# A change to a kernel

A Trainium2 kernel in raw Bass. Each change is traced through the code before it is run; then its result is given, and at the end why.

## The inputs

From the reference program:

~~~python
D_MODEL = 1024
BATCH = 1
SEQ = 256
DEPTH = 2
ATTN_GROUPS = ((128, 1), (512, 4), (2048, 16))
N_GROUPS = 3
ATTN_HEADS = 8
ATTN_HEAD_DIM = 128
ATTN_WIDTH = ATTN_HEADS * ATTN_HEAD_DIM
RET_HEADS = 4
RET_KEY_DIM = 256
RET_VAL_DIM = 512
RET_QK_WIDTH = RET_HEADS * RET_KEY_DIM
RET_V_WIDTH = RET_HEADS * RET_VAL_DIM
RET_CHUNK = 128
ROPE_BASE = 10000.0
D_FF = 2816
CONV_WIDTH = 3
PLE_DIM = 256
MAX_POS_OFFSET = 4096
IN_SIZES = (N_GROUPS * 3 * ATTN_WIDTH, RET_QK_WIDTH, RET_QK_WIDTH, RET_V_WIDTH, RET_V_WIDTH, D_MODEL, D_MODEL)
N_IN = sum(IN_SIZES)
DN_ALPHA = (2 * DEPTH) ** 0.25
DN_BETA = (8 * DEPTH) ** -0.25
LN_EPS = 1e-5
GN_EPS = 1e-6
kernel_name = 'hybrid_dilated_attn_retention_convffn_deepnorm'
_drawn_inputs = setup_inputs
def setup_inputs(seed: int = 0) -> dict:
    key = jax.random.key(seed)
    ks = jax.random.split(key, 20)
    f32 = jnp.float32
    def nrm(k, shape, scale):
        return jax.random.normal(k, shape, f32) * scale
    x = nrm(ks[0], (BATCH, SEQ, D_MODEL), 1.0)
    p = nrm(ks[1], (DEPTH, BATCH, SEQ, PLE_DIM), 1.0)
    offset = jax.random.randint(ks[2], (BATCH, 1), 0, MAX_POS_OFFSET, dtype=jnp.int32)
    positions = offset + jnp.arange(SEQ, dtype=jnp.int32)[None, :]
    w_in = nrm(ks[3], (DEPTH, D_MODEL, N_IN), D_MODEL ** -0.5)
    w_attn_proj = nrm(ks[4], (DEPTH, ATTN_WIDTH, D_MODEL), ATTN_WIDTH ** -0.5)
    w_ret_proj = nrm(ks[5], (DEPTH, RET_V_WIDTH, D_MODEL), RET_V_WIDTH ** -0.5)
    ret_gn_g = 1.0 + nrm(ks[6], (DEPTH, RET_V_WIDTH), 0.02)
    ret_gn_b = nrm(ks[7], (DEPTH, RET_V_WIDTH), 0.02)
    w_out = nrm(ks[8], (DEPTH, D_MODEL, D_MODEL), D_MODEL ** -0.5 * DN_BETA)
    ln1_g = 1.0 + nrm(ks[9], (DEPTH, D_MODEL), 0.02)
    ln1_b = nrm(ks[10], (DEPTH, D_MODEL), 0.02)
    w_up = nrm(ks[11], (DEPTH, D_MODEL, 2 * D_FF), D_MODEL ** -0.5)
    conv_w = nrm(ks[12], (DEPTH, CONV_WIDTH, 2 * D_FF), CONV_WIDTH ** -0.5)
    conv_b = nrm(ks[13], (DEPTH, 2 * D_FF), 0.02)
    w_down = nrm(ks[14], (DEPTH, D_FF, D_MODEL), D_FF ** -0.5 * DN_BETA)
    w_ple_gate = nrm(ks[15], (DEPTH, D_MODEL, D_MODEL), D_MODEL ** -0.5)
    w_ple_proj = nrm(ks[16], (DEPTH, PLE_DIM, D_MODEL), PLE_DIM ** -0.5 * DN_BETA)
    ln2_g = 1.0 + nrm(ks[17], (DEPTH, D_MODEL), 0.02)
    ln2_b = nrm(ks[18], (DEPTH, D_MODEL), 0.02)
    return {'x': x, 'p': p, 'positions': positions, 'w_in': w_in, 'w_attn_proj': w_attn_proj, 'w_ret_proj': w_ret_proj, 'ret_gn_g': ret_gn_g, 'ret_gn_b': ret_gn_b, 'w_out': w_out, 'ln1_g': ln1_g, 'ln1_b': ln1_b, 'w_up': w_up, 'conv_w': conv_w, 'conv_b': conv_b, 'w_down': w_down, 'w_ple_gate': w_ple_gate, 'w_ple_proj': w_ple_proj, 'ln2_g': ln2_g, 'ln2_b': ln2_b}
def setup_inputs(seed=0):
    import zlib
    import numpy as np
    out = dict(_drawn_inputs(seed))
    spreads = {}
    factors = {'ret_gn_g': 8.0, 'ret_gn_b': 8.0, 'conv_b': 6.12}
    for name, (base, spread) in spreads.items():
        noise = np.random.default_rng([zlib.crc32(name.encode()), seed]).standard_normal(out[name].shape)
        drawn = base * np.exp(spread * noise) if base else spread * noise
        out[name] = __import__('jax').numpy.asarray(drawn.astype(out[name].dtype))
    for name, factor in factors.items():
        out[name] = (out[name] * factor).astype(out[name].dtype)
    return out
~~~

## The kernel

This version passes the check below. Parts that the changes do not touch are left out, as marked.

~~~python
from contextlib import ExitStack
import concourse.bass as bass
import numpy as np
from concourse import mybir
F32 = mybir.dt.float32
F32R = mybir.dt.float32r
I32 = mybir.dt.int32
ACT = mybir.ActivationFunctionType
ALU = mybir.AluOpType
AX = mybir.AxisListType
P = 128
D = 1024
# ... lines 13 to 15 left out
KT = D // P
# ... lines 17 to 19 left out
RH = 4
# ... lines 21 to 29 left out
CH = 256
CE = KT * CH
RING = 3
RQ0 = NG * 3 * D
RK0, RV0, RG0 = RQ0 + D, RQ0 + 2 * D, RQ0 + 4 * D
GA0, GR0 = RQ0 + 6 * D, RQ0 + 7 * D
# ... lines 36 to 57 left out
CC_DEC = CC_MASK + TT * 512
CC_ID = CC_DEC + RH * 256
CC_FREQ = CC_ID + P
NCC = CC_FREQ + 1
# ... lines 62 to 67 left out
def program(nc, x, xT, positions, w_in, w_attn_proj, w_ret_proj, w_out, w_up, w_down,
            w_ple_gate, ple_operands, ln_rows, feature_params, constants, out):
    ctx = ExitStack()
    with ctx:
        def sb(name, shape, dt=F32):
            return ctx.enter_context(nc.sbuf_tensor(name, shape, dt))
        def sem(name):
            return ctx.enter_context(nc.semaphore(name))
        raw = sb("raw", [P, RING, CE])
        w_hi = sb("w_hi", [P, RING, CE], F32R)
        w_lo = sb("w_lo", [P, RING, CE], F32R)
        X = sb("X", [P, TT, D])
# ... lines 80 to 84 left out
        const = sb("const", [P, NCC])
# ... lines 86 to 120 left out
        ln_gb = view(0, (2, D))
        Y = view(2048, (TT, D))
        ple = view(4096, (TT, D))
# ... lines 124 to 132 left out
        last_raw = view(6144, (CE,))
        mask = const[:, CC_MASK:CC_DEC].rearrange("p (t k) -> p t k", t=TT)
        decay = const[:, CC_DEC:CC_ID].rearrange("p (h k) -> p h k", h=RH)
        ident = const[:, CC_ID:CC_ID + P]
# ... lines 137 to 139 left out
        rs_gn = stat[:, 18:20]
        st_ln = stat[:, 20:44].rearrange("p (t s) -> p t s", t=TT)
        mv_ln = stat[:, 44:48].rearrange("p (t s) -> p t s", t=TT)
        ve_ln = stat[:, 48:50]
        rs_ln = stat[:, 50:52]
        neg_max = stat[:, 52:54]
        row_sum = stat[:, 54:56]
        row_inv = stat[:, 56:58]
        row_max = stat[:, 58:60]
        half_neg = stat[:, 60:62]
        pair = [ctx.enter_context(nc.psum_tensor(f"bank{i}", [P, 2, 512], F32)) for i in range(2)]
# ... lines 151 to 157 stand in the diff
        merge_low, sig_ready, up_low, up_centre = (sem(n) for n in ("merge_low", "sig_ready", "up_low", "up_centre"))
        bank_read = [sem(f"bank_read{i}") for i in range(4)]
        ident_in, angle_in, const_in, feat_in, rows_in, stored = (sem(n) for n in (
            "ident_in", "angle_in", "const_in", "feat_in", "rows_in", "stored"))
        x_in = [sem(f"x_in{t}") for t in range(TT)]
        angle_step, rotary_ready = sem("angle_step"), sem("rotary_ready")
        exponent_set, zeros_set, hpad_zeroed = sem("exponent_set"), sem("zeros_set"), sem("hpad_zeroed")
        xT_hi_ready, xT_lo_ready = sem("xT_hi_ready"), sem("xT_lo_ready")
        scores_done, scores_masked, row_max_ready, neg_max_ready = (sem(n) for n in (
            "scores_done", "scores_masked", "row_max_ready", "neg_max_ready"))
        exp_done, inv_ready, prob_ready = sem("exp_done"), sem("inv_ready"), sem("prob_ready")
        probT_done, probT_copied, pv_done = sem("probT_done"), sem("probT_copied"), sem("pv_done")
        attn_hi_ready, attn_lo_ready = sem("attn_hi_ready"), sem("attn_lo_ready")
        mix_low, rope_products, roped_ready = sem("mix_low"), sem("rope_products"), sem("roped_ready")
        rv_hi_ready = sem("rv_hi_ready")
        ret_scores_done, decayed_ready, ret_av_done = sem("ret_scores_done"), sem("decayed_ready"), sem("ret_av_done")
        decayed_hi_ready, decayed_lo_ready = sem("decayed_hi_ready"), sem("decayed_lo_ready")
        gn_stats, gn_mean_var, gn_var_eps, gn_rstd, ret_y_ready = (sem(n) for n in (
            "gn_stats", "gn_mean_var", "gn_var_eps", "gn_rstd", "ret_y_ready"))
        ret_yT_done, ret_affine, ret_gated = sem("ret_yT_done"), sem("ret_affine"), sem("ret_gated")
        ret_hi_ready, ret_lo_ready = sem("ret_hi_ready"), sem("ret_lo_ready")
        mid_ready, mid_hi_ready, mid_lo_ready = sem("mid_ready"), sem("mid_hi_ready"), sem("mid_lo_ready")
        acc_part_done = sem("acc_part_done")
        ln_sum, ln_stats, ln_mean_var, ln_var_eps, ln_rstd, ln_by_g = (sem(n) for n in (
            "ln_sum", "ln_stats", "ln_mean_var", "ln_var_eps", "ln_rstd", "ln_by_g"))
        x_rows, lnT_done = sem("x_rows"), sem("lnT_done")
        last_loaded, last_hi_ready, last_lo_ready = sem("last_loaded"), sem("last_hi_ready"), sem("last_lo_ready")
        residual_ready = sem("residual_ready")
        ple_ready, products_ready = sem("ple_ready"), sem("products_ready")
        conv_first, conv_ready, gelu_ready = sem("conv_first"), sem("conv_ready"), sem("gelu_ready")
# ... lines 188 to 201 left out
        def _(sp):
            def load(l, g, c, src, width=CE):
                s = slot(l, c)
                dst = raw[:, s, 0:width]
                if len(src.shape) == 3:
                    dst = dst.rearrange("p (k n) -> p k n", k=src.shape[1])
                sp.wait_ge(lo_ready, g + c + 1)
                sp.dma_start(dst, src).then_inc(raw_loaded[s], 16)
            def part(w, l, k0, nk, n0, n):
                v = w.rearrange("l (k p) n -> l p k n", p=P)
                return v[l:l + 1, :, bass.ds(k0, nk), bass.ds(n0, n)].rearrange("l p k n -> (l p) k n")
            def rows(l, r):
                sp.dma_start(ln_gb, ln_rows[l:l + 1, 2 * r * D:2 * (r + 1) * D].rearrange("l n -> (l n)")
                             .partition_broadcast(P).rearrange("p (r n) -> p r n", r=2)).then_inc(rows_in, 16)
            def x_tile(t):
                sp.dma_start(X[:, t, :], x[t * P:(t + 1) * P, :]).then_inc(x_in[t], 16)
            def mixer_loads(l, j, c_from):
                rv, v0, v12, g01 = VALUES
                cols = [None] * C_MIX
                for u in range(2):
                    cols[rv + u] = j * RV + RV0 + u * CH
                    cols[v12 + u] = j * CH + (3 * (u + 1 if slot(l, v12) < RING - 1 else 2 - u) + 2) * D
                    cols[g01[u]] = j * RV + RG0 + u * CH
                cols[v0] = j * CH + 2 * D
                for i in range(6):
                    cols[3 + i] = j * CH + (3 * (i // 2) + i % 2) * D
                cols[9] = j * CH + RQ0
# ... lines 229 to 238 stand in the diff
            x_tile(1)
# ... lines 240 to 246 stand in the diff
                    sp.dma_start(const[:, 0:CC_ID], constants[:, 0:CC_ID]).then_inc(const_in, 16)
                    for i in range(DEPTH):
                        sp.dma_start(feat[:, i, :], feature_params[i, :, :]).then_inc(feat_in, 16)
                    mixer_loads(0, 0, 5)
                else:
                    mixer_loads(l, 0, 0)
                for j in range(1, NJ):
                    mixer_loads(l, j, 0)
                g = L0 + C_MERGE
                load(l, g, 0, part(w_in, l, 0, KT, GA0, CH))
                load(l, g, 1, part(w_in, l, 0, KT, GR0, CH))
                load(l, g, 2, part(w_ret_proj, l, 0, KT, 0, CH))
                load(l, g, 3, part(w_ret_proj, l, KT, KT, 0, CH))
                load(l, g, 4, part(w_attn_proj, l, 0, KT, 0, CH))
                for j in range(NJ - 2):
                    g = L0 + C_MERGE + j * 6
                    load(l, g, 5, part(w_in, l, 0, KT, j * CH + GA0 + CH, CH))
                    load(l, g, 6, part(w_out, l, j * 2, 2, 0, D))
                    load(l, g, 7, part(w_in, l, 0, KT, j * CH + GR0 + CH, CH))
                    load(l, g, 8, part(w_ret_proj, l, 0, KT, j * CH + CH, CH))
                    load(l, g, 9, part(w_ret_proj, l, KT, KT, j * CH + CH, CH))
                    load(l, g, 10, part(w_attn_proj, l, 0, KT, j * CH + CH, CH))
                g = L0
                load(l, g, C_PLE - 7, part(w_in, l, 0, KT, GA0 + (NJ - 1) * CH, CH))
                load(l, g, C_PLE - 6, part(w_in, l, 0, KT, GR0 + (NJ - 1) * CH, CH))
                sp.wait_ge(ret_lo_ready, (l + 1) * NJ)
                sp.wait_ge(attn_lo_ready, (l + 1) * 2 * NJ + 2)
                rows(l, 0)
                load(l, g, C_PLE - 5, part(w_ret_proj, l, 0, KT, (NJ - 1) * CH, CH))
                load(l, g, C_PLE - 4, part(w_ret_proj, l, KT, KT, (NJ - 1) * CH, CH))
                load(l, g, C_PLE - 3, part(w_attn_proj, l, 0, KT, (NJ - 1) * CH, CH))
                load(l, g, C_PLE - 2, part(w_out, l, 2 * NJ - 4, 2, 0, D))
                load(l, g, C_PLE - 1, part(w_out, l, 2 * NJ - 2, 2, 0, D))
                for u in range(2):
                    load(l, g, C_PLE + u, ple_operands[l:l + 1, u, :, :].rearrange("l p n -> (l p) n"), CE_PLE)
                for j in range(NJ):
                    load(l, g, C_PLE + 2 + j, part(w_ple_gate, l, 0, KT, j * CH, CH))
                sp.wait_ge(chunk_done, L0 + C_PLE + RING)
                sp.dma_start(last_raw.rearrange("p (k n) -> p k n", k=2), part(w_down, l, 2 * NF - 2, 2, 0, D))\
                  .then_inc(last_loaded, 16)
                load(l, g, C_MLP, part(w_up, l, 0, KT, 0, CH))
                load(l, g, C_MLP + 1, part(w_up, l, 0, KT, D_FF, CH))
                with sp.Fori(0, NF - 3) as i:
                    g = sp.snap(L0 + C_MLP + i * 3)
                    load(l, g, 2, part(w_up, l, 0, KT, i * CH + CH, CH))
                    load(l, g, 3, part(w_up, l, 0, KT, i * CH + D_FF + CH, CH))
                    load(l, g, 4, part(w_down, l, i * 2, 2, 0, D))
                g = L0
                sp.wait_ge(x_rows, 4 * (2 * l + 1))
                rows(l, 1)
                for i in (NF - 2, NF - 1):
                    load(l, g, TAIL + 2 * (i - NF + 2), part(w_up, l, 0, KT, i * CH, CH))
                    load(l, g, TAIL + 2 * (i - NF + 2) + 1, part(w_up, l, 0, KT, i * CH + D_FF, CH))
                for i in range(2):
                    load(l, g, TAIL + 4 + i, part(w_down, l, 2 * (NF - 3 + i), 2, 0, D))
            for t in range(TT):
                for h in range(2):
                    v = slice(h * 512, (h + 1) * 512)
                    sp.wait_ge(x_rows, 4 * (2 * DEPTH - 1) + 2 * t + h + 1)
                    sp.dma_start(out[t * P:(t + 1) * P, v], X[:, t, v]).then_inc(stored, 16)
            sp.wait_ge(stored, 16 * 2 * TT)
        @block.scalar
        def _(act):
            def value(e):
                return e if isinstance(e, int) else act.snap(e)
            def to_hi(l, g, r, c):
                s = slot(l, c)
                act.wait_ge(raw_loaded[s], r + 16 * ((c + l * (C_LAYER % RING)) // RING + 1))
                act.wait_ge(chunk_done, g + c + 1)
                nc.scalar.activation(w_hi[:, s, :], raw[:, s, :], ACT.Copy).then_inc(hi_ready, 1)
            def copy_out(g, c, b, dst, scale=1.0, func=ACT.Copy):
# ... lines 318 to 322 left out
            def x_high(m, t):
                for h in range(2):
                    act.wait_ge(lnT_done, m * 4 + 2 * t + h + 1)
                    nc.scalar.activation(xT_hi[:, 4 * h:4 * h + 4, t * P:(t + 1) * P],
                                         acc[2 * t + h][:, :].rearrange("p (k t) -> p k t", k=4),
                                         ACT.Copy).then_inc(xT_hi_ready, 1)
            def copy_probT(a, n):
                act.wait_ge(probT_done, n)
                for t in range(TT):
                    ins = nc.scalar.activation(probT[:, a, t, :], acc[t][:, :], ACT.Copy)
                ins.then_inc(probT_copied, 1)
            def finish_ret(l, j, done, src):
# ... lines 335 to 344 left out
                nc.scalar.activation(ret_hi[:, j * 4:j * 4 + 4, :], ret_t, ACT.Copy).then_inc(ret_hi_ready, 1)
            def finish_attn(j, done):
                for a in range(2):
                    act.wait_ge(pv_done, done * 2 - 1 + a)
                    nc.scalar.activation(attn_hi[:, j * 2 + a, :].rearrange("p (m r) -> p r m", r=2),
                                         acc[a][:, 0:SEQ].rearrange("p (r m) -> p r m", r=2),
                                         ACT.Copy).then_inc(attn_hi_ready, 1)
            def mid_high(n, slot=0):
                act.wait_ge(mid_ready, n)
                nc.scalar.activation(mid_hi[:, slot, :, :], mid, ACT.Copy).then_inc(mid_hi_ready, 1)
            def mixer(l, j):
# ... lines 356 to 368 left out
                def retention_scores():
                    copy_probT(0, it2 + 1)
                    act.wait_ge(decayed_ready, it + 1)
                    nc.scalar.activation(decayed_hi, decayed, ACT.Copy).then_inc(decayed_hi_ready, 1)
                for c in range(C_MIX):
                    if j or c:
                        to_hi(l, g, r, c + 2)
# ... lines 376 to 383 left out
                    if c in (rv, rv + 1):
                        t = c - rv
                        if one_by_one:
                            act.wait_ge(chunk_done, g + c + 1 + RING)
                            nc.scalar.activation(rv_hi[:, :, t * CH:(t + 1) * CH],
                                                 bank[c][:, :].rearrange("p (t n) -> p t n", t=TT),
                                                 ACT.Copy).then_inc(rv_hi_ready, 1)
                        else:
# ... lines 392 to 395 left out
                            nc.scalar.activation(rv_hi[:, t, :], bank[bank_of(c)][:, :], ACT.Copy).then_inc(rv_hi_ready, 1)
                    if c == v0:
                        copy_out(g, c, bank_of(c), att_v0[:, it % 2, :, :])
                    if c in range(3, 11):
                        act.wait_ge(chunk_done, g + c + 1 + RING)
                        nc.scalar.activation(qk[:, c - 3, :, :] if c < 9 else roped[:, c - 9, :, :],
                                             pair[pair_of(c)][:, :, SEQ:2 * SEQ], ACT.Copy,
# ... lines 403 to 405 left out
                    if c in (v12, v12 + 1):
                        t = c - v12
                        if t == 0:
                            act.wait_ge(tile_done, tiles + 1 + (not one_by_one))
                        else:
                            act.wait_ge(chunk_done, g + c + 1 + RING)
                        nc.scalar.activation(att_v12[:, :, t, :], bank[bank_of(c)][:, :].rearrange("p (g n) -> p g n", g=2),
                                             ACT.Copy).then_inc(bank_read[bank_of(c)], 1)
                    if c == 14:
                        exp(1)
                    for u in range(2):
                        if c == g01[u]:
# ... lines 418 to 432 stand in the diff
                R0 = l * R_LAYER
                n2 = 2 * l
                mixer(l, 0)
                for j in range(1, NJ):
                    mixer(l, j)
                def gate_low(c, j, u):
                    act.wait_ge(chunk_done, L0 + c + 1 + RING)
                    nc.scalar.activation(gate_sum[:, u, :, :], pair[u][:, :, SEQ:2 * SEQ], ACT.Copy).then_inc(merge_low, 1)
                def gate_sigmoid(j, u):
                    act.wait_ge(bank_read[2 * u], l * USES[2 * u] + U_MERGE[2 * u] + 2 * j + 2)
                    nc.scalar.activation(sig[:, u, :].rearrange("p (a b) -> p a b", a=2), gate_sum[:, u, :, :],
                                         ACT.Sigmoid).then_inc(sig_ready, 1)
                def product_low(c, j, u):
                    act.wait_ge(chunk_done, L0 + c + 1 + RING)
                    nc.scalar.activation(prod_sum[:, u, :, :], pair[u][:, :, SEQ:2 * SEQ], ACT.Copy).then_inc(merge_low, 1)
                nm = l * (NJ + NF)
                c0 = C_MERGE
                for c in range(5):
                    to_hi(l, L0, R0, c0 + c + 2)
# ... lines 452 to 467 left out
                for j in range(1, NJ - 1):
                    c0 = C_MERGE + (j - 1) * 6
                    for c in range(5, 11):
                        to_hi(l, L0, R0, c0 + c + 2)
# ... lines 472 to 485 left out
                for c in range(C_PLE - 7, C_PLE - 2):
                    to_hi(l, L0, R0, c + 2)
# ... lines 488 to 497 left out
                to_hi(l, L0, R0, C_PLE)
                to_hi(l, L0, R0, C_PLE + 1)
                to_hi(l, L0, R0, C_PLE + 2)
                x_high(n2 + 1, 0)
                for u in range(2):
                    act.wait_ge(chunk_done, L0 + C_PLE + u + 1 + RING)
                    for t in range(TT):
                        nc.scalar.activation(ple[:, t, u * 512:(u + 1) * 512], bank[2 * u + t][:, :],
                                             ACT.Copy).then_inc(bank_read[2 * u + t], 1)
                    if u == 0:
                        to_hi(l, L0, R0, C_PLE + 3)
                x_high(n2 + 1, 1)
                to_hi(l, L0, R0, C_PLE + 4)
                for j in range(NJ):
                    to_hi(l, L0, R0, C_PLE + 5 + j) if j < 2 else None
# ... lines 513 to 515 left out
                    if j == 2:
                        act.wait_ge(last_loaded, 16 * (l + 1))
                        nc.scalar.activation(last_hi, last_raw, ACT.Copy).then_inc(last_hi_ready, 1)
                        to_hi(l, L0 + C_MLP, R0 + 16 * C_MLP // RING, 1)
                def take_low(g, c, half, n):
                    act.wait_ge(chunk_done, g + c + 1 + RING)
                    act.wait_ge(mid_ready, n)
                    nc.scalar.activation(hpad[:, 2 * half:2 * half + 2, 2:2 + SEQ], pair[half][:, :, SEQ:2 * SEQ],
                                         ACT.Copy).then_inc(up_low, 1)
# ... lines 525 to 534 left out
                def take_whole(g, c, half, n, i):
# ... lines 536 to 539 left out
                    nc.scalar.activation(hpad[:, 2 * half:2 * half + 2, 2:2 + SEQ], src, ACT.Copy)\
# ... lines 541 to 547 left out
                to_hi(l, g, r, 2)
                take_low(g, 0, 0, nm)
                take_centre(0, 0)
                to_hi(l, g, r, 3)
# ... lines 552 to 554 left out
                def steady(g, r, i, first=False):
                    n = value(nm + i + 1)
                    if not first:
                        to_hi(l, g, r, 3)
                    to_hi(l, g, r, 4)
                    mid_high(n)
                    take_low(g, 2, 0, n)
                    to_hi(l, g, r, 5)
# ... lines 563 to 572 left out
                to_hi(l, L0, R0, TAIL + 1)
                to_hi(l, L0, R0, TAIL + 2)
                mid_high(n)
                take_low(L0, TAIL, 0, n)
                to_hi(l, L0, R0, TAIL + 3)
# ... lines 578 to 581 left out
                to_hi(l, L0, R0, TAIL + 4)
                mid_high(n + 1, slot=1)
                take_low(L0, TAIL + 2, 0, n + 1)
                to_hi(l, L0, R0, TAIL + 5)
# ... lines 586 to 588 left out
                if l < DEPTH - 1:
                    to_hi(l + 1, L0 + C_LAYER, R0 + R_LAYER, 0)
                mid_high(n + 2, slot=2)
                if l < DEPTH - 1:
                    g = L0 + C_LAYER
                    r = R0 + R_LAYER
                    to_hi(l + 1, g, r, 1)
                    to_hi(l + 1, g, r, 2)
                    x_high(n2 + 2, 0)
                    x_high(n2 + 2, 1)
        @block.vector
        def _(dve):
            def value(e):
                return e if isinstance(e, int) else dve.snap(e)
            def to_lo(l, g, c):
                dve.wait_ge(hi_ready, g + c + 1)
                s = slot(l, c)
                nc.vector.tensor_tensor(w_lo[:, s, :], raw[:, s, :], w_hi[:, s, :].bitcast(F32),
                                        ALU.subtract).then_inc(lo_ready, 1)
            def count_side_lo(n):
                dve.wait_ge(side_lo_ready, n)
                nc.vector.memset(stat[:, 76:77], 0.0).then_inc(lo_ready, 1)
            def mid_low(n, slot):
                dve.wait_ge(mid_hi_ready, n)
                nc.vector.tensor_tensor(mid_lo[:, slot, :, :], mid, mid_hi[:, slot, :, :].bitcast(F32),
                                        ALU.subtract).then_inc(mid_lo_ready, 1)
            def summed(n, q):
                t, h = q // 2, q % 2
                v = (slice(None), t, slice(h * 512, (h + 1) * 512))
# ... lines 618 to 636 left out
            def rows(n, t):
                dve.wait_ge(rows_in, 16 * (n + 1))
                for h in range(2):
                    v = (slice(None), t, slice(h * 512, (h + 1) * 512))
                    nc.vector.scalar_tensor_tensor(out=Y[v], in0=Y[v], scalar=mv_ln[:, t, 0:1],
                                                   in1=ln_gb[:, 0, h * 512:(h + 1) * 512],
                                                   op0=ALU.subtract, op1=ALU.mult).then_inc(ln_by_g, 1)
                dve.wait_ge(ln_rstd, n * TT + t + 1)
                for h in range(2):
                    v = (slice(None), t, slice(h * 512, (h + 1) * 512))
# ... lines 647 to 650 left out
            def x_low(m, t):
                for h in range(2):
                    dve.wait_ge(xT_hi_ready, m * 4 + 2 * t + h + 1)
                    v = (slice(None), slice(4 * h, 4 * h + 4), slice(t * P, (t + 1) * P))
                    nc.vector.tensor_tensor(xT_lo[v], acc[2 * t + h][:, :].rearrange("p (k t) -> p k t", k=4),
                                            xT_hi[v].bitcast(F32), ALU.subtract).then_inc(xT_lo_ready, 1)
            nc.vector.memset(zero_r.bitcast(F32), 0.0).then_inc(zeros_set, 1)
            nc.vector.memset(stat[:, 64:65], 0.0).then_inc(lo_ready, RING)
# ... lines 659 to 669 left out
            def angles():
                ang, turns = rope_c[:, 0, :], rope_c[:, 1, :]
                dve.wait_ge(angle_in, 16)
                dve.wait_ge(ident_in, 16)
                angle(nc.vector.tensor_copy(cosT[:, :], sinT[:, :].bitcast(I32)))
                angle(nc.vector.tensor_scalar(ang, cosT[:, :], const[:, CC_FREQ:CC_FREQ + 1], None, ALU.mult))
                angle(nc.vector.tensor_scalar(turns, ang, 1.0 / TWO_PI, ROUND, ALU.mult, ALU.add))
                angle(nc.vector.tensor_scalar(turns, turns, ROUND, None, ALU.subtract))
                for part_of_2pi in (C1, C2, C3):
                    angle(nc.vector.scalar_tensor_tensor(out=ang, in0=turns, scalar=-part_of_2pi, in1=ang,
                                                         op0=ALU.mult, op1=ALU.add))
                angle(nc.vector.tensor_scalar(sinT[:, :], ang, PI_IN, -PI_IN, ALU.min, ALU.max))
                angle(nc.vector.scalar_tensor_tensor(out=turns, in0=sinT[:, :], scalar=-1.0, in1=sinT[:, :],
# ... lines 683 to 696 stand in the diff
                dve.wait_ge(ret_affine, done + 1)
                nc.vector.tensor_tensor(ret_t, ret_t, silu, ALU.mult).then_inc(ret_gated, 1)
                dve.wait_ge(ret_hi_ready, done + 1)
                nc.vector.tensor_tensor(ret_lo[:, bass.ds(j * 4, 4), :], ret_t,
                                        ret_hi[:, bass.ds(j * 4, 4), :].bitcast(F32),
                                        ALU.subtract).then_inc(ret_lo_ready, 1)
            def finish_attn(j, done):
                for a in range(2):
                    dve.wait_ge(attn_hi_ready, done * 2 - 1 + a)
                    nc.vector.tensor_tensor(attn_lo[:, j * 2 + a, :].rearrange("p (m r) -> p r m", r=2),
                                            acc[a][:, 0:SEQ].rearrange("p (r m) -> p r m", r=2),
                                            attn_hi[:, j * 2 + a, :].bitcast(F32).rearrange("p (m r) -> p r m", r=2),
                                            ALU.subtract).then_inc(attn_lo_ready, 1)
            def mixer(l, j):
# ... lines 711 to 720 left out
                def rotate(i):
# ... lines 722 to 734 left out
                    nc.vector.tensor_tensor(roped[:, i, 0, :], rope_c[:, 0, :], rope_s[:, 1, :], ALU.subtract)
# ... lines 736 to 757 left out
                def decay_scores():
# ... lines 759 to 763 left out
                    nc.vector.tensor_tensor(decayed_lo, decayed, decayed_hi.bitcast(F32),
                                            ALU.subtract).then_inc(decayed_lo_ready, 1)
# ... lines 766 to 777 left out
                for c in range(C_MIX):
# ... lines 779 to 781 left out
                    if j or c:
                        to_lo(l, g, c + 2)
# ... lines 784 to 787 left out
                    if c in (rv, rv + 1):
                        t = c - rv
                        dve.wait_ge(rv_hi_ready, it2 + t + 1)
                        if one_by_one:
                            nc.vector.tensor_tensor(rv_lo[:, :, t * CH:(t + 1) * CH],
                                                    bank[c][:, :].rearrange("p (t n) -> p t n", t=TT),
                                                    rv_hi[:, :, t * CH:(t + 1) * CH].bitcast(F32), ALU.subtract)\
                              .then_inc(bank_read[c], 1)
                        else:
                            nc.vector.tensor_tensor(rv_lo[:, t, :], bank[bank_of(c)][:, :], rv_hi[:, t, :].bitcast(F32),
                                                    ALU.subtract).then_inc(bank_read[bank_of(c)], 1)
# ... lines 799 to 809 left out
                    if c == 14:
                        normalise(1)
                        dve.wait_ge(gn_rstd, it + 1)
                        nc.vector.tensor_scalar(ret_y[:, 0, :], bank[3][:, :], mv_gn[:, 0, 0:1], rs_gn[:, 0:1],
                                                ALU.subtract, ALU.mult).then_inc(bank_read[3], 1)
                        nc.vector.tensor_scalar(ret_y[:, 1, :], acc[3][:, :], mv_gn[:, 1, 0:1], rs_gn[:, 1:2],
                                                ALU.subtract, ALU.mult).then_inc(ret_y_ready, 1)
            for l in range(DEPTH):
# ... lines 818 to 849 left out
                for c in range(5):
                    to_lo(l, L0, c0 + c + 2)
# ... lines 852 to 860 left out
                for j in range(1, NJ - 1):
                    c0 = C_MERGE + (j - 1) * 6
                    for c in range(5, 11):
                        to_lo(l, L0, c0 + c + 2)
# ... lines 865 to 872 left out
                for c in range(C_PLE - 7, C_PLE - 2):
                    to_lo(l, L0, c + 2)
# ... lines 875 to 881 left out
                to_lo(l, L0, C_PLE)
# ... lines 883 to 889 left out
                to_lo(l, L0, C_PLE + 1)
# ... lines 891 to 896 left out
                to_lo(l, L0, C_PLE + 3)
                x_low(n2 + 1, 1)
                to_lo(l, L0, C_PLE + 4)
                nc.vector.memset(hpad[:, :, 0:2], 0.0).then_inc(hpad_zeroed, 1)
                for j in range(NJ):
                    if j < 2:
                        to_lo(l, L0, C_PLE + 5 + j)
# ... lines 904 to 911 left out
                    if j == 2:
                        dve.wait_ge(last_hi_ready, l + 1)
                        nc.vector.tensor_tensor(last_lo, last_raw, last_hi.bitcast(F32), ALU.subtract)\
                          .then_inc(last_lo_ready, 1)
                        to_lo(l, L0 + C_MLP, 1)
# ... lines 917 to 942 left out
                to_lo(l, g, 2)
# ... lines 944 to 947 left out
                to_lo(l, g, 3)
                up_sum(1, 0)
                taps(1, 0)
                def steady(g, i, first=False):
                    gated(value(l * NF + i))
                    if not first:
                        to_lo(l, g, 3)
                    mid_low(value(nm + i + 1), 0)
                    to_lo(l, g, 4)
                    up_sum(0, value(i + 1))
                    to_lo(l, g, 5)
# ... lines 959 to 967 left out
                to_lo(l, L0, TAIL + 1)
                mid_low(nm + NF - 2, 0)
                to_lo(l, L0, TAIL + 2)
                up_sum(0, NF - 2)
                to_lo(l, L0, TAIL + 3)
# ... lines 973 to 976 left out
                to_lo(l, L0, TAIL + 4)
                mid_low(nm + NF - 1, 1)
                up_sum(0, NF - 1)
                to_lo(l, L0, TAIL + 5)
# ... lines 981 to 986 left out
                if l < DEPTH - 1:
                    g = L0 + C_LAYER
                    to_lo(l + 1, g, 0)
# ... lines 990 to 993 left out
                    to_lo(l + 1, g, 1)
# ... lines 995 to 1008 left out
        def _(pool):
            nc.gpsimd.memset(half_neg, -0.5).then_inc(exponent_set, 1)
            pool.wait_ge(exponent_set, 1)
            def to_side_lo(l, g, c):
                pool.wait_ge(hi_ready, g + c + 1)
                s = slot(l, c)
                nc.gpsimd.tensor_tensor(w_lo[:, s, :], raw[:, s, :], w_hi[:, s, :].bitcast(F32),
                                        ALU.subtract).then_inc(side_lo_ready, 1)
# ... lines 1017 to 1037 left out
        def _(pe):
# ... lines 1039 to 1045 left out
            def weights_ready(g, c):
                pe.wait_ge(lo_ready, g + c + 1 + RING)
            def transposed(l, g, c, b, src_hi, src_lo, k0=0, start=(True, True), stop=True):
                weights_ready(g, c)
                hi, lo = w_hi[:, slot(l, c), :], w_lo[:, slot(l, c), :]
                for m in range(2):
                    for k in range(KT):
                        o = k * CH + m * P
                        ins = split_product(bank[b][:, m * SEQ:(m + 1) * SEQ], hi[:, o:o + P], lo[:, o:o + P],
                                            src_hi[:, k0 + k, :], src_lo[:, k0 + k, :],
                                            start[m] and k == 0, stop and k == KT - 1 and (start[1] or m == 1))
                ins.then_inc(chunk_done, 1)
            def both_parts(l, g, c, p, src, k0=0, first=True, last=True):
                weights_ready(g, c)
                hi, lo = w_hi[:, slot(l, c), :], w_lo[:, slot(l, c), :]
                for m in range(2):
                    for k in range(KT):
# ... lines 1063 to 1068 stand in the diff
                                 start=False, stop=last and k == KT - 1)
                ins.then_inc(chunk_done, 1)
            def one_part(l, g, c, p, src):
                weights_ready(g, c)
                hi, lo = w_hi[:, slot(l, c), :], w_lo[:, slot(l, c), :]
                for m in range(2):
                    for k in range(KT):
                        o = k * CH + m * P
                        ins = split_product(pair[p][:, m, 0:SEQ], hi[:, o:o + P], lo[:, o:o + P],
                                            src[:, k, 0, :], src[:, k, 1, :], k == 0, k == KT - 1)
                ins.then_inc(chunk_done, 1)
            def token_half(l, c, b, t, ks=range(KT)):
                hi, lo = w_hi[:, slot(l, c), :], w_lo[:, slot(l, c), :]
                for k in ks:
                    ins = split_product(bank[b][:, t * CH:(t + 1) * CH],
                                        xT_hi[:, k, t * P:(t + 1) * P], xT_lo[:, k, t * P:(t + 1) * P],
                                        hi[:, k * CH:(k + 1) * CH], lo[:, k * CH:(k + 1) * CH],
                                        k == 0, k == KT - 1)
                if t:
                    ins.then_inc(chunk_done, 1)
            def two_chunks(l, c, b, t, ks=range(KT), every_second=False):
                def tokens(x, k):
                    return x[:, k, t:SEQ:2] if every_second else x[:, k, t * P:(t + 1) * P]
                both = slice(slot(l, c), slot(l, c) + 2) if slot(l, c) < RING - 1 else slice(0, RING, RING - 1)
                for k in ks:
                    ins = split_product(bank[b][:, :].rearrange("p (u n) -> p u n", u=2),
                                        tokens(xT_hi, k), tokens(xT_lo, k),
                                        w_hi[:, both, k * CH:(k + 1) * CH], w_lo[:, both, k * CH:(k + 1) * CH],
# ... lines 1097 to 1101 left out
            def by_token(l, g, c, b):
                weights_ready(g, c)
                for t in range(TT):
                    token_half(l, c, b, t)
            def x_tile_ready(m, t):
                pe.wait_ge(xT_lo_ready, m * 4 + 2 * t + 2)
            def keep_clock(n):
                for _ in range(n):
                    mm(bank[0][:, :], zero_r[:, 0:P], zero_r, start=True, stop=True)
            def mid_tile(hi, lo, t, slot, part=None, parts=2, first=False):
                for h in range(2):
                    for k in range(2):
                        o = k * D + h * 512
                        ins = split_product(acc[2 * t + h][:, :],
# ... lines 1116 to 1118 left out
                                            first and k == 0, part is not None and k == 1)
                    if part is not None and h < parts:
                        ins.then_inc(part, 1)
                return ins
            def from_mid(l, g, c, n, first=False):
                pe.wait_ge(mid_lo_ready, n)
                weights_ready(g, c)
                hi, lo = w_hi[:, slot(l, c), :], w_lo[:, slot(l, c), :]
# ... lines 1127 to 1150 left out
            def attend(done):
                pe.wait_ge(probT_copied, done * 2)
                for a in range(2):
                    d = slice(a * P, (a + 1) * P)
# ... lines 1155 to 1162 left out
            def mixer(l, j):
# ... lines 1164 to 1168 left out
                def bank_free(c):
                    b = 2 * pair_of(c) if c in range(3, 11) else bank_of(c)
                    pe.wait_ge(bank_read[b], used[b] + reads_before(b, c) + 1)
                    if c == 3:
                        pe.wait_ge(bank_read[1], used[1] + reads_before(1, c) + 1)
                    if c == 4:
                        pe.wait_ge(ret_affine, it + 1)
                    if c == 11:
                        pe.wait_ge(bank_read[0], used[0] + reads_before(0, c) + 1)
# ... lines 1178 to 1184 left out
                def behind(c):
# ... lines 1186 to 1204 left out
                    if c == 13:
# ... lines 1206 to 1208 left out
                        b = bank_of(rv + 1)
                        pe.wait_ge(bank_read[b], used[b] + reads_before(b, rv + 2) + 1)
                        pe.wait_ge(bank_read[3], l * USES[3] + j + 1)
                        for o, (dst, t) in enumerate(((bank[3], 0), (acc[3], 0), (acc[3], 1))):
                            v = slice(o * P, (o + 1) * P)
                            ins = split_product(dst[:, :], decayed_hi[:, v], decayed_lo[:, v],
                                                rv_hi[:, t, :], rv_lo[:, t, :], o < 2, o != 1)
                        ins.then_inc(ret_av_done, 1)
                begin = 0 if j else 3
                if not j and not l:
# ... lines 1219 to 1235 stand in the diff
                    weights_ready(g, 0)
                    token_half(l, 0, 0, 0)
                    bank_free(1)
                    weights_ready(g, 1)
                    pe.wait_ge(side_lo_ready, 2 * l)
                    two_chunks(l, 1, 1, 0, range(4))
                    transpose_x(2 * l - 1, 1)
                    two_chunks(l, 1, 1, 0, range(4, KT))
                    x_tile_ready(2 * l, 1)
                    token_half(l, 0, 0, 1)
                    bank_free(2)
                    two_chunks(l, 1, 2, 1)
                for c in range(begin, C_MIX):
# ... lines 1249 to 1251 left out
                    bank_free(c)
                    if c in (rv, v12):
                        weights_ready(g, c + 1)
                        two_chunks(l, c, bank_of(c), 0, every_second=c == v12)
                        bank_free(c + 1)
                        two_chunks(l, c, bank_of(c + 1), 1, every_second=c == v12)
                    elif c == v0:
                        by_token(l, g, c, bank_of(c))
                        behind(c)
                    elif c in range(3, 11):
                        both_parts(l, g, c, pair_of(c), xT_both)
                        behind(c)
                    else:
                        transposed(l, g, c, bank_of(c), xT_hi, xT_lo)
# ... lines 1266 to 1277 stand in the diff
                for j in range(1, NJ):
                    mixer(l, j)
                def pair_free(p, n):
                    pe.wait_ge(bank_read[2 * p], l * USES[2 * p] + n + 1)
                def gate(c, u, j):
                    pair_free(u, U_MERGE[2 * u] + 2 * j)
                    both_parts(l, L0, c, u, xT_both)
                def last_mids(mids, n, between=None):
                    for t in range(TT):
                        for i, (c, slot_of_mid) in enumerate(mids):
                            if t and i == len(mids) - 1 and between is not None:
                                transpose_x(between, 0)
                            if t == 0:
# ... lines 1291 to 1293 left out
                                else:
                                    weights_ready(L0, c)
                            if c is None:
                                hi, lo = last_hi, last_lo
                            else:
                                hi, lo = w_hi[:, slot(l, c), :], w_lo[:, slot(l, c), :]
# ... lines 1300 to 1339 left out
                for u in range(2):
                    weights_ready(L0, C_PLE + u)
                    s = slot(l, C_PLE + u)
                    hi, lo = w_hi[:, s, :], w_lo[:, s, :]
# ... lines 1344 to 1353 left out
                for j in range(2):
                    pe.wait_ge(bank_read[j], l * USES[j] + (U_PLE[j] + 2))
                    if j:
                        weights_ready(L0, C_PLE + 3)
                    else:
                        pe.wait_ge(side_lo_ready, 2 * l + 1)
                    token_half(l, C_PLE + 2 + j, j, 0)
# ... lines 1361 to 1363 left out
                for j in range(2):
                    token_half(l, C_PLE + 2 + j, j, 1)
                for j in range(2, NJ):
                    pe.wait_ge(bank_read[j], l * USES[j] + (U_PLE[j] + 2))
                    by_token(l, L0, C_PLE + 2 + j, j)
# ... lines 1369 to 1393 left out
def constant_table():
    t = np.zeros((P, NCC), np.float64)
# ... lines 1396 to 1410 left out
    t[:, CC_ID:CC_ID + P] = np.eye(P)
# ... lines 1412 to 1414 left out
def kernel(**inputs):
# ... lines 1416 to 1425 left out
    arrays = {
        "x": a["x"].reshape(SEQ, D), "xT": a["x"].reshape(SEQ, D).T, "positions": a["positions"],
        "w_in": a["w_in"], "w_attn_proj": a["w_attn_proj"], "w_ret_proj": a["w_ret_proj"], "w_out": a["w_out"],
# ... lines 1429 to 1431 left out
        "feature_params": feature_params, "constants": constant_table(),
# ... lines 1433 to 1436 left out
    out = nc.dram_tensor("out", (SEQ, D), F32, kind="ExternalOutput").ap()
    program(nc, *aps, out)
    r = _run(nc, [arrays], core_ids=[0])
    return r.results[0]["out"].reshape(1, SEQ, D)
~~~

## The check

Each version is built for the chip and then run in the instruction-level simulator with its race detector on. The run must end, and the outputs must be finite and agree with the reference within bounds. A version can fail by a data race, a semaphore race, a deadlock, NaN or inf, wrong values, a read of memory that it has not written, or a refusal by the build. The simulator fills memory that was never written with NaN and refuses most reads of bytes that still belong to an earlier tile.

## Change 1, to the kernel above

~~~diff
--- before.py
+++ after.py
@@ -151,7 +151,8 @@
         bank = [pair[i // 2][:, i % 2, :] for i in range(4)]
         acc = [ctx.enter_context(nc.psum_tensor(f"acc{i}", [P, 512], F32)) for i in range(4)]
         raw_loaded = [sem(f"raw_loaded{s}") for s in range(RING)]
-        first_loaded, first_hi, first_lo = sem("first_loaded"), sem("first_hi"), sem("first_lo")
+        first_loaded = [sem(f"first_loaded{c}") for c in range(2)]
+        first_hi, first_lo = sem("first_hi"), sem("first_lo")
         hi_ready = sem("hi_ready")
         lo_ready, side_lo_ready = sem("lo_ready"), sem("side_lo_ready")
         chunk_done, tile_done = sem("chunk_done"), sem("tile_done")
@@ -229,10 +230,10 @@
                 cols[10] = j * CH + RK0
                 for c in range(c_from, C_MIX):
                     load(l, l * C_LAYER + j * C_MIX, c, part(w_in, l, 0, KT, cols[c], CH))
+            sp.dma_start(const[:, CC_ID:NCC], constants[:, CC_ID:NCC]).then_inc(ident_in, 16)
             x_tile(0)
-            sp.dma_start(const[:, CC_ID:NCC], constants[:, CC_ID:NCC]).then_inc(ident_in, 16)
             sp.dma_start(raw[:, 0, 0:CE // 2].rearrange("p (k n) -> p k n", k=4),
-                         part(w_in, 0, 0, 4, 2 * D, CH)).then_inc(first_loaded, 16)
+                         part(w_in, 0, 0, 4, 2 * D, CH)).then_inc(first_loaded[0], 16)
             sp.wait_ge(x_in[0], 16)
             sp.dma_start(raw[:, 0, CE // 2:CE].rearrange("p (k n) -> p k n", k=4),
                          part(w_in, 0, 4, 4, 2 * D, CH)).then_inc(raw_loaded[0], 16)
@@ -240,7 +241,10 @@
             for l in range(DEPTH):
                 L0 = l * C_LAYER
                 if l == 0:
-                    load(l, 0, 1, part(w_in, 0, 0, KT, RV0, CH))
+                    sp.dma_start(raw[:, 1, 0:CE // 2].rearrange("p (k n) -> p k n", k=4),
+                                 part(w_in, 0, 0, 4, RV0, CH)).then_inc(first_loaded[1], 16)
+                    sp.dma_start(raw[:, 1, CE // 2:CE].rearrange("p (k n) -> p k n", k=4),
+                                 part(w_in, 0, 4, 4, RV0, CH)).then_inc(raw_loaded[1], 16)
                     load(l, 0, 2, part(w_in, 0, 0, KT, RV0 + CH, CH))
                     load(l, 0, 3, part(w_in, 0, 0, KT, 0, CH))
                     load(l, 0, 4, part(w_in, 0, 0, KT, D, CH))
@@ -418,15 +422,19 @@
                             copy_out(g, c, bank_of(c), silu[:, 2 * u:2 * u + 2, :], func=ACT.Silu)
                     if c == 12:
                         retention_scores()
+            x_high(0, 0)
             act.dma_start(sinT[:, :].bitcast(I32), positions.rearrange("a t -> (a t)").partition_broadcast(P))\
                .then_inc(angle_in, 16)
-            x_high(0, 0)
-            act.wait_ge(first_loaded, 16)
-            nc.scalar.activation(w_hi[:, 0, 0:CE // 2], raw[:, 0, 0:CE // 2], ACT.Copy).then_inc(first_hi, 1)
-            act.wait_ge(raw_loaded[0], 16)
-            nc.scalar.activation(w_hi[:, 0, CE // 2:CE], raw[:, 0, CE // 2:CE], ACT.Copy).then_inc(hi_ready, 1)
+            def quarters_to_hi(c):
+                act.wait_ge(first_loaded[c], 16)
+                for q in range(4):
+                    if q == 2:
+                        act.wait_ge(raw_loaded[c], 16)
+                    v = slice(q * CE // 4, (q + 1) * CE // 4)
+                    nc.scalar.activation(w_hi[:, c, v], raw[:, c, v], ACT.Copy).then_inc(first_hi if q < 3 else hi_ready, 1)
+            quarters_to_hi(0)
             x_high(0, 1)
-            to_hi(0, 0, 0, 1)
+            quarters_to_hi(1)
             to_hi(0, 0, 0, 2)
             for l in range(DEPTH):
                 L0 = l * C_LAYER
@@ -683,14 +691,18 @@
                                                      op0=ALU.mult, op1=ALU.max))
                 angle(nc.vector.tensor_scalar(cosT[:, :], turns, -1.0, TWO_PI / 4, ALU.mult, ALU.add))
             x_low(0, 0)
-            dve.wait_ge(first_hi, 1)
-            nc.vector.tensor_tensor(w_lo[:, 0, 0:CE // 2], raw[:, 0, 0:CE // 2],
-                                    w_hi[:, 0, 0:CE // 2].bitcast(F32), ALU.subtract).then_inc(first_lo, 1)
-            dve.wait_ge(hi_ready, 1)
-            nc.vector.tensor_tensor(w_lo[:, 0, CE // 2:CE], raw[:, 0, CE // 2:CE],
-                                    w_hi[:, 0, CE // 2:CE].bitcast(F32), ALU.subtract).then_inc(lo_ready, 1)
+            def quarters_to_lo(c):
+                for q in range(4):
+                    if q < 3:
+                        dve.wait_ge(first_hi, 3 * c + q + 1)
+                    else:
+                        dve.wait_ge(hi_ready, c + 1)
+                    v = slice(q * CE // 4, (q + 1) * CE // 4)
+                    nc.vector.tensor_tensor(w_lo[:, c, v], raw[:, c, v], w_hi[:, c, v].bitcast(F32),
+                                            ALU.subtract).then_inc(first_lo if q < 3 else lo_ready, 1)
+            quarters_to_lo(0)
             x_low(0, 1)
-            to_lo(0, 0, 1)
+            quarters_to_lo(1)
             to_lo(0, 0, 2)
             angles()
             def finish_ret(j, done):
@@ -1063,6 +1075,7 @@
                         o = k * CH + m * P
                         mm(pair[p][:, m, :], hi[:, o:o + P], src[:, k0 + k, :, :].rearrange("p a t -> p (a t)"),
                            start=first and k == 0, stop=False)
+                for m in range(2):
                     for k in range(KT):
                         o = k * CH + m * P
                         ins = mm(pair[p][:, m, SEQ:2 * SEQ], lo[:, o:o + P], src[:, k0 + k, 0, :],
@@ -1219,17 +1232,28 @@
                     bank_free(0)
                     x_tile_ready(0, 0)
                     pe.wait_ge(first_lo, 1)
-                    token_half(l, 0, 0, 0, range(4))
+                    token_half(l, 0, 0, 0, range(2))
+                    pe.wait_ge(first_lo, 2)
+                    token_half(l, 0, 0, 0, range(2, 4))
                     pe.wait_ge(x_in[1], 16)
                     for h in range(2):
                         transpose_half(0, 1, h)
+                    pe.wait_ge(first_lo, 3)
+                    token_half(l, 0, 0, 0, range(4, 6))
                     weights_ready(g, 0)
-                    token_half(l, 0, 0, 0, range(4, KT))
+                    token_half(l, 0, 0, 0, range(6, KT))
                     x_tile_ready(0, 1)
                     token_half(l, 0, 0, 1)
-                    for c in (1, 2):
-                        bank_free(c)
-                        by_token(l, g, c, c)
+                    bank_free(1)
+                    for q in range(4):
+                        if q < 3:
+                            pe.wait_ge(first_lo, 3 + q + 1)
+                        else:
+                            weights_ready(g, 1)
+                        token_half(l, 1, 1, 0, range(2 * q, 2 * q + 2))
+                    token_half(l, 1, 1, 1)
+                    bank_free(2)
+                    by_token(l, g, 2, 2)
                 if not j and l:
                     x_tile_ready(2 * l, 0)
                     bank_free(0)
@@ -1266,12 +1290,12 @@
                         behind(c)
             pe.wait_ge(zeros_set, 1)
             pe.wait_ge(bank_read[0], 1)
-            keep_clock(6)
+            keep_clock(10)
             pe.wait_ge(ident_in, 16)
             pe.wait_ge(x_in[0], 16)
             for h in range(2):
                 transpose_half(0, 0, h)
-            keep_clock(4)
+            keep_clock(10)
             for l in range(DEPTH):
                 L0 = l * C_LAYER
                 mixer(l, 0)
~~~

### Trace

**Step 1. Hunks in order.**
- Semaphores: `first_loaded` becomes a list of two, one more semaphore in total.
- SP head: the `ident_in` DMA goes before `x_tile(0)`, and the first half of chunk 0 signals `first_loaded[0]`.
- SP, `l == 0`: `load(l, 0, 1, ...)` becomes two half DMAs into `raw[:, 1]`, on `first_loaded[1]` and `raw_loaded[1]`.
- ACT: the `sinT` DMA goes behind `x_high(0, 0)`. `quarters_to_hi(c)` for c = 0, 1 writes `w_hi` in quarters, on `first_hi` and `hi_ready`.
- DVE: `quarters_to_lo(c)` writes `w_lo` in quarters, on `first_lo` and `lo_ready`.
- PE `both_parts`: the low products run after the high products of both m, in `pair[p]`.
- PE first mixer: chunks 0 and 1 are consumed by quarter in banks 0 and 1. Chunk 2 stays with `by_token`.
- PE head: `keep_clock` counts go 6 to 10 and 4 to 10.

**Step 2. SP loads.** Which waits did `load(l, 0, 1, ...)` carry? It had `sp.wait_ge(lo_ready, 2)`. `nc.vector.memset(stat[:, 64:65], 0.0).then_inc(lo_ready, RING)` seeds 3, so that wait protected no earlier use of slot 1; this is the slot's first write. The halves write columns 0..1023 and 1024..2047 with k 0..3 and 4..7 of `RV0`, four k of 256 columns each. They are disjoint and together cover the chunk. Each half has its own semaphore, so neither can fill the other's count; that matches the Trainium skill's DMA page, where two in-flight DMAs on one semaphore are the hazard.

**Step 3. The next increment of `raw_loaded[1]`.** Chunk 4 loads slot 1 after `lo_ready >= 5`. The count is 3 from the seed, 4 after chunk 0's last quarter, 5 after chunk 1's last quarter. That last quarter follows `hi_ready >= 2`, whose ACT instruction follows `raw_loaded[1] >= 16`. The first increment is therefore complete, and `to_hi` for chunk 4 asks for 16 * (4 // 3 + 1) = 32. Chunk 3 on slot 0 works the same way with `lo_ready >= 4`.

Could chunk 4's DMA overwrite quarters 0 to 2 while DVE still reads them? Only the fourth subtract raises `lo_ready`. The Trainium skill's VectorE page says a next op does not start until the pipe is empty, and its PSUM page calls the VectorE queue strict FIFO. The earlier reads are finished. ACT's reads of those quarters are covered by the DVE waits on `first_hi` 4, 5 and 6.

**Step 4. ACT quarters.** v is 0:512, 512:1024, 1024:1536, 1536:2048. For q = 0, 1 the wait is `first_loaded[c]`, which covers 0:1024. At q == 2 comes `raw_loaded[c] >= 16`, which covers 1024:2048. No quarter reads bytes not yet landed. `slot(0, 0)` = 0 and `slot(0, 1)` = 1 are implied by the load sites and the count formula, so indexing by c is right. The dropped `chunk_done >= 2` guards reuse of `w_hi` slot 1, and nothing has used it yet. The next use, chunk 4, waits `chunk_done >= 5`, and its printed `to_hi` is untouched.

**Step 5. DVE quarters.** `first_hi` runs 1, 2, 3 for chunk 0 and 4, 5, 6 for chunk 1; only ACT raises it. DVE waits 3 * c + q + 1: 1, 2, 3, then 4, 5, 6. The last quarters wait `hi_ready` 1 and 2. `to_lo(0, 0, 2)` then waits 3, as before. The operands are the earlier SBUF fp32 and F32R tensors with narrower columns, starting at the same partition.

**Step 6. PE quarters.** `token_half` reads k * 256 to (k + 1) * 256, so quarter q holds k = 2q and 2q + 1. Chunk 0: `first_lo` 1 goes with `range(2)`, 2 with `range(2, 4)`, 3 with `range(4, 6)`, and `weights_ready(g, 0)` = `lo_ready >= 4` with `range(6, KT)`. Chunk 1: waits 4, 5, 6 go with k pairs 0, 2, 4, then `lo_ready >= 5` with k = 6, 7. Every product has its weights, and each k from 0 to 7 occurs once.

Start happens only at k == 0 and stop at k == 7. The transposes between chunk 0's parts belong to x tile 1, whose readers use `acc[2 * t + h]`, that is `acc[2]` and `acc[3]`, not bank 0. The start of t = 1 clears bits over the bank, but t = 0 has received all its products by then, so no partial sum is lost. `token_half(l, 1, 1, 1)` raises `chunk_done` once, as `by_token` did. Chunk 1's x tile 1 operand is covered by `x_tile_ready(0, 1)` earlier in PE order. `bank_free(1)` and `bank_free(2)` remain.

**Step 7. Does the new interleaving close a cycle?** PE needs `first_lo` 2 and `x_in[1]` before transposing tile 1. ACT's `quarters_to_hi(0)` needs only DMAs. DVE's `quarters_to_lo(0)` needs only ACT. ACT then takes `x_high(0, 1)`, which waits `lnT_done` 3 and 4, and PE issues those before its `first_lo >= 3` wait. DVE's `x_low(0, 1)` follows ACT. `quarters_to_hi(1)` waits for two DMAs that SP issues after `x_tile(1)` with no engine wait between. The chain advances.

**Step 8. The `sinT` DMA.** It now waits behind `x_high(0, 0)`, hence on PE's first transposes, which need `ident_in` and `x_in[0]`. The printed reader is `angles()`, which comes after `to_lo(0, 0, 2)` and waits `angle_in >= 16`. No printed PE step before chunk 2 needs the angles. The `ident_in` DMA moving earlier changes neither its count nor its two waiters.

**Step 9. `both_parts`.** Each `pair[p][:, m, :]` is 512 fp32, one bank. Highs of m = 0 start bank 0 of the pair, and highs of m = 1 start the other bank, so neither start clears the other's bits. Lows then add into SEQ:2*SEQ with `start=False`, after their own highs. Order of addition inside each bank is unchanged. `o` is recomputed in the low loop, and m is bound by the new loop. The increment rides on m = 1, k = 7, the last matmul; PE matmuls complete in program order, so m = 0's lows are covered. With `first=False` no start occurs in either form.

**Step 10. `keep_clock`.** The extra matmuls write `bank[0]` from zeros after `zeros_set` and `bank_read[0] >= 1`. No printed reader takes bank 0 before chunk 0, and the k == 0 start overwrites them. Left-out lines hold the seeds of `bank_read` and `chunk_done`; the diff does not touch them.

**Step 11. Weighing.** No fault was followed to a failure. The riskiest new access is PE reading partial quarters of `w_lo` slot 1, closed by `pe.wait_ge(first_lo, 3 + q + 1)` against DVE's increment number 3 * c + q + 1. Next is the unguarded pair of DMAs into slot 1, closed by first use and by chunk 4's `lo_ready >= 5`. The forecast is that this version passes.

Verdict before the run: it passes the check (chance of passing: 93 in 100).

### Result

The version passed the check. It also gave the right result on a Trainium2 chip.

## Why change 1 passed

A near version failed with a semaphore race:

~~~text
SemaphoreRace: Activation (I-558) waits for semaphore $103 first_loaded >= 16, which can be met by SP (I-54) (incremented it to 16) and also by SP (I-58) (incremented it to 32): on hardware the wait may pass after either.
~~~

From that version to this one:

~~~diff
--- before.py
+++ after.py
@@ -152,5 +152,6 @@
         acc = [ctx.enter_context(nc.psum_tensor(f"acc{i}", [P, 512], F32)) for i in range(4)]
         raw_loaded = [sem(f"raw_loaded{s}") for s in range(RING)]
-        first_loaded, first_hi, first_lo = sem("first_loaded"), sem("first_hi"), sem("first_lo")
+        first_loaded = [sem(f"first_loaded{c}") for c in range(2)]
+        first_hi, first_lo = sem("first_hi"), sem("first_lo")
         hi_ready = sem("hi_ready")
         lo_ready, side_lo_ready = sem("lo_ready"), sem("side_lo_ready")
@@ -233,5 +234,5 @@
             x_tile(0)
             sp.dma_start(raw[:, 0, 0:CE // 2].rearrange("p (k n) -> p k n", k=4),
-                         part(w_in, 0, 0, 4, 2 * D, CH)).then_inc(first_loaded, 16)
+                         part(w_in, 0, 0, 4, 2 * D, CH)).then_inc(first_loaded[0], 16)
             sp.wait_ge(x_in[0], 16)
             sp.dma_start(raw[:, 0, CE // 2:CE].rearrange("p (k n) -> p k n", k=4),
@@ -242,5 +243,5 @@
                 if l == 0:
                     sp.dma_start(raw[:, 1, 0:CE // 2].rearrange("p (k n) -> p k n", k=4),
-                                 part(w_in, 0, 0, 4, RV0, CH)).then_inc(first_loaded, 16)
+                                 part(w_in, 0, 0, 4, RV0, CH)).then_inc(first_loaded[1], 16)
                     sp.dma_start(raw[:, 1, CE // 2:CE].rearrange("p (k n) -> p k n", k=4),
                                  part(w_in, 0, 4, 4, RV0, CH)).then_inc(raw_loaded[1], 16)
@@ -426,5 +427,5 @@
                .then_inc(angle_in, 16)
             def quarters_to_hi(c):
-                act.wait_ge(first_loaded, 16 * (c + 1))
+                act.wait_ge(first_loaded[c], 16)
                 for q in range(4):
                     if q == 2:
~~~

The place most easily broken is the first half of chunk 0. In this version its DMA ends in `.then_inc(first_loaded[0], 16)`, the half of chunk 1 in `.then_inc(first_loaded[1], 16)`, and the reader waits `act.wait_ge(first_loaded[c], 16)`. Each wait can be met by one DMA only.

The near version put both on a single `first_loaded`, with waits of `16 * (c + 1)`. SP waits for `x_in[0]` between the two DMAs, and nothing on SP waits for the first of them. The message ties this down: the wait for 16 "can be met by SP (I-54)" and "also by SP (I-58)". The rule comes from the message and from the Trainium skill's DMA page, which says up to 16 engines finish independently and that two DMAs in flight on one semaphore can fill each other's count. On a chip, ACT could then have read `raw[:, 0, 0:CE // 2]` before all of it landed (not run).

`raw_loaded[0]` and `raw_loaded[1]` keep one DMA each in flight. The next load of slot 0 or 1 waits for `lo_ready` 4 or 5, raised by the last quarter's subtract, which follows the ACT wait for 16.

The trace in hindsight. The forecast was right. One reason in step 3 is too strong: the VectorE page adds that a next op that is not held starts earlier, and these subtracts all start in the same quadrant, so an empty pipe does not show that the earlier reads are finished. What remains for that point is the in-order queue, and the race detector reported nothing there. Step 2 said "Each half has its own semaphore, so neither can fill the other's count", but of the two halves of chunk 1; what separates this version from the near one is that the first half of chunk 0 and the first half of chunk 1 each have their own semaphore. Step 3 closed the same hazard on `raw_loaded`: seed 3, then 4 and 5, and 16 * (4 // 3 + 1) = 32. The `first_hi` waits recount to 1 to 6.

Step 6 placed the tile 1 transposes in `acc[2]` and `acc[3]` by way of the readers, since the body of `transpose_half` is left out. Step 10 left the seeds of `bank_read` and `chunk_done` open, and step 4 inferred the slots from the load sites. The result settles these doubts for the simulator run, and the right result on the chip supports them for that run.

To carry over. When one load is split into several DMAs that may be in flight together, check that each wait below the total count names a semaphore that no DMA outside its count raises, unless that increment is ordered after the wait or after the increments the wait counts.
